# A change to a kernel

A Trainium2 kernel in raw Bass. Each change is traced through the code before it is run; then its result is given, and at the end why.

## The inputs

From the reference program:

~~~python
D_MODEL = 1024
BATCH = 1
SEQ = 2048
DEPTH = 1
DEC_BATCH = 8
DEC_SEQ = 16
PAST_LEN = 128
CHUNK = 64
D_MIX = D_MODEL
D_A = D_MIX // 2
D_B = D_MIX - D_A
N_GROUPS_A = 4
GROUP_DIM_A = D_A // N_GROUPS_A
GMLP_CHUNK = 128
N_HEADS_B = 8
HEAD_DIM_B = D_B // N_HEADS_B
LEFT_CHUNKS = 8
BAND = (LEFT_CHUNKS + 1) * CHUNK
MAX_REL = 128
N_REL = 2 * MAX_REL + 1
D_IN = 3 * D_A + 4 * D_B
ALPHA = (2 * DEPTH) ** 0.25
BETA = (8 * DEPTH) ** -0.25
LN_EPS = 1e-5
kernel_name = "hybrid_gmlp_bandattn_stream_step"
_drawn_inputs = setup_inputs
def setup_inputs(seed: int = 0) -> dict:
    key = jax.random.key(seed)
    ks = jax.random.split(key, 13)
    kv_past = min(LEFT_CHUNKS * CHUNK, PAST_LEN)
    def nrm(k, shape):
        return jax.random.normal(k, shape, jnp.float32)
    return {
        'x_prompt': nrm(ks[0], (BATCH, SEQ, D_MODEL)),
        'x_sample': nrm(ks[1], (DEC_BATCH, DEC_SEQ, D_MODEL)),
        'cache_k': nrm(ks[2], (DEPTH, DEC_BATCH, kv_past, N_HEADS_B, HEAD_DIM_B)),
        'cache_v': nrm(ks[3], (DEPTH, DEC_BATCH, kv_past, N_HEADS_B, HEAD_DIM_B)),
        'w_in': nrm(ks[4], (DEPTH, D_MODEL, D_IN)) * (D_MODEL ** -0.5),
        'w_sgu': nrm(ks[5], (DEPTH, N_GROUPS_A, GMLP_CHUNK, GMLP_CHUNK)) * (GMLP_CHUNK ** -0.5),
        'b_sgu': 1.0 + 0.1 * nrm(ks[6], (DEPTH, N_GROUPS_A, GMLP_CHUNK)),
        'ln_v_g': 1.0 + 0.1 * nrm(ks[7], (DEPTH, D_A)),
        'ln_v_b': 0.02 * nrm(ks[8], (DEPTH, D_A)),
        'rel_bias': 0.2 * nrm(ks[9], (DEPTH, N_HEADS_B, N_REL)),
        'w_out': nrm(ks[10], (DEPTH, D_MIX, D_MODEL)) * (D_MIX ** -0.5 * BETA),
        'ln_g': 1.0 + 0.1 * nrm(ks[11], (DEPTH, D_MODEL)),
        'ln_b': 0.02 * nrm(ks[12], (DEPTH, D_MODEL)),
    }
def setup_inputs(seed=0):
    import zlib
    import numpy as np
    out = dict(_drawn_inputs(seed))
    spreads = {}
    factors = {'b_sgu': 4.051, 'ln_v_b': 2.957, 'rel_bias': 8.0, 'ln_b': 2.906}
    for name, (base, spread) in spreads.items():
        noise = np.random.default_rng([zlib.crc32(name.encode()), seed]).standard_normal(out[name].shape)
        drawn = base * np.exp(spread * noise) if base else spread * noise
        out[name] = __import__('jax').numpy.asarray(drawn.astype(out[name].dtype))
    for name, factor in factors.items():
        out[name] = (out[name] * factor).astype(out[name].dtype)
    return out
~~~

## The kernel

This version passes the check below. Parts that the changes do not touch are left out, as marked.

~~~python
import numpy as np
import concourse.bass as bass
from concourse import mybir
from contextlib import ExitStack
P = 128
D = 1024
KC = D // P
SEQ = 2048
SB, SN = 8, 16
T = SEQ + SB * SN
TILES = T // P
PTILES = SEQ // P
GRP = 4
HD = 64
HEADS = 8
PAST = 128
SKEYS = PAST + SN
WIN = 640
CLIP = 128
REL = 6 * P
KEEP = 512
NEAR = 320
CHUNKS = [(0, 512), (512, 512), (1024, 384), (1408, 384), (1792, 384)]
NCH = len(CHUNKS)
PIECES = 4
ALPHA = 2.0 ** 0.25
EPS = 1e-5
QSCALE = -(HD ** -0.5)
MASKED = 3.0e38
KR = 6
TAIL = 2
GROUPS = [("z", 0), ("z", 1)] + [("va", g) for g in range(GRP)]
# ... lines 33 to 35 left out
NGROUPS = len(GROUPS)
SINGLE = range(6, 24)
V_FIRST = 24
SLOT = [4, None, 0, 1, 2, 3, 4, 0, 1, 2, 3, 4, 0, 1, 2, 3, 4, 0, 1, 2, 0, 1, 3, 4, 0, 1, 2, 3]
LOADED_BEFORE = [SLOT[:i].count(s) for i, s in enumerate(SLOT)]
LOADS_IN = {i: [i + 2] for i in SINGLE}
LOADS_IN.update({6: [7, 8], 22: [24, 25, 26], 23: [27]})
SPLITS_IN = {(i, 2): [i + 1] for i in SINGLE}
SPLITS_IN.update({(23, 0): [24], (23, 1): [25], (23, 2): [26], (23, 3): [27]})
V_EARLY = 9
def projections():
    events = [("chunk", i, c) for c in range(NCH) for i in range(2)]
    events += [("va", t) for t in range(TILES)]
    events += [("chunk", i, c) for i in SINGLE for c in range(NCH)]
    return events + [("v", t) for t in range(TILES)]
EVENTS = projections()
DONE = {event: n + 1 for n, event in enumerate(EVENTS)}
def banks():
    place, used, chunk = {}, [0] * NCH, 0
    for event in EVENTS:
        if event[0] == "chunk":
            b, chunk = chunk % NCH, chunk + 1
        else:
            b = event[1] % 4 if event[0] == "va" else 1 + 2 * (event[1] % 2)
        place[event] = (b, used[b])
        used[b] += 1
    return place, used
BANK, BANK_USED = banks()
def stores():
    place, count, turn = {}, [0] * 4, 0
    for event in EVENTS:
        if event[0] == "chunk":
            kind = GROUPS[event[1]][0]
            slots = [(turn + j) % 4 for j in range({"u": 0, "q": 2, "k": 2}.get(kind, 1))]
            turn += len(slots)
        elif event[0] == "va":
            slots = [2 + event[1] % 2] + ([0] if event[1] == TILES - 1 else [])
            turn = 0
        else:
            slots = [2 + event[1] % 2]
# ... lines 76 to 79 left out
STAGED, STORES = stores()
OPENING_STORES = [len(range(s, 2 * NCH, 4)) for s in range(4)]
STORES_BEFORE_V = [STORES[0], STORES[1], STAGED["v", 0][0][1], STAGED["v", 1][0][1]]
def counted(kinds):
    out = {}
    for event in EVENTS:
        if event[0] == "chunk" and GROUPS[event[1]][0] in kinds:
            out[event] = len(out) + 1
    return out
HANDED = counted(("z", "za", "q", "k"))
U_COUNT = counted(("u",))
ZA_COUNT = counted(("za",))
STREAM_AFTER = 4
def key_tiles(t):
    return min(t, 4) + 1
def unit_order():
    units = []
    for t in range(PTILES):
        units += [("pair", t, p) for p in range(GRP)]
        if STREAM_AFTER <= t < STREAM_AFTER + SB:
            units.append(("stream", t - STREAM_AFTER, None))
    return units
UNITS = unit_order()
NU = len(UNITS)
PLACE = {(kind, a, b): u for u, (kind, a, b) in enumerate(UNITS)}
def heads_of(u):
    return 2 if UNITS[u][0] == "pair" else 1
def turned_groups(u):
    kind, t, _ = UNITS[u]
    return -(-2 * key_tiles(t) // 4) if kind == "pair" else 2
def before(count):
    out = [0]
    for u in range(NU):
        out.append(out[-1] + count(u))
    return out
HEADS_BEFORE = before(heads_of)
GROUPS_BEFORE = before(turned_groups)
STREAMS_BEFORE = before(lambda u: UNITS[u][0] == "stream")
TILES_BEFORE = before(lambda u: UNITS[u][0] == "pair" and UNITS[u][2] == GRP - 1)
def gate_step(tile):
    return PLACE["pair", tile, GRP - 1] + 2
V_STEPS = 2 * (TILES - V_EARLY)
STEPS = V_STEPS + 4 * TILES
ORDER = [*range(PTILES - 1), PTILES, PTILES - 1]
START = [V_STEPS + 4 * n for n in range(TILES)]
SPLIT = [s - 1 for s in START]
GATED = [gate_step(t) for t in range(PTILES)] + [PLACE["stream", SB - 1, None] + 3]
Y_LOAD = [max(START[max(n - 2, 0)] + 1 - 7 * (n < 2), GATED[ORDER[n]] + 1) for n in range(TILES)]
X_LOAD = [V_STEPS + 1, V_STEPS + 1] + [START[n - 2] + 7 for n in range(2, TILES)]
POOL_TILES = TILES - TAIL
def key_runs(t):
    if t == 2:
        return [(0, 1, 0), (0, 3, P)]
    if t < 4:
        return [(0, t + 1, 0)]
    first = (t - 4) % KR
    n = min(5, KR - first)
    n = 3 if n == 5 else n
    return [(first, n, 512 - n * P), ((first + n) % KR, 5 - n, 512)]
def score_columns(t):
    return (key_runs(t)[0][2], 512 if t == 2 else key_tiles(t) * P)
def skewed(s_skew, heads, queries, past, keys):
    first = WIN - 1 - past
    flat = s_skew.rearrange("h i m -> h (i m)")[heads, first:first + queries * REL]
    return flat.rearrange("h (i m) -> i h m", m=REL)[:, :, 0:keys]
def hybrid_stream_step(nc, x, x_t, w_all, w_o, w_sgu, b_sgu, ln_v_g, ln_v_b, rel_rev, ln_g, ln_b,
                       cache_k, cache_v, y_out, v_all, k_tail, gv_out):
    f32, f32r = mybir.dt.float32, mybir.dt.float32r
    ALU = mybir.AluOpType
    ACT = mybir.ActivationFunctionType
    ctx = ExitStack()
    with ctx:
        def dram(name, shape, dt=f32):
            return nc.dram_tensor(name, shape, dt).ap()
        def sem(name):
            return ctx.enter_context(nc.semaphore(name))
# ... lines 156 to 163 left out
        def at(name, offset, shape, dt=f32):
            return nc.alloc_sbuf_tensor_at(name, [P, *shape], dt, offset=base + offset)
# ... lines 166 to 187 left out
        qs, ks = at("qs", here, [GRP, P]), at("ks", here + 2048, [GRP, P])
        ident = at("ident", here + 4096, [P])
        here += 4096 + 512
        minus_half, eps, far = at("minus_half", here, [1]), at("eps", here + 32, [1]), at("far", here + 64, [1])
        stats_v, mv_v, rstd_v = at("stats_v", here + 96, [6]), at("mv_v", here + 128, [2]), at("rstd_v", here + 160, [1])
        here += 192
        slab = ctx.enter_context(nc.sbuf_tensor("slab", [P, (here + base - nc.sbuf_base) // 4], f32))
        q = [at(f"q{s}", x_at[0] + 4096 * s, [2 * GRP, P], f32r) for s in range(2)]
        k = at("k", x_at[0] + 8192, [2 * GRP, KR * P], f32r)
        bias = at("bias", x_at[1], [2 * NEAR + HEADS * NEAR])
        prob = [at(f"prob{s}", x_at[1] + 12800 + 2560 * s, [WIN]) for s in range(4)]
        z = [at(f"z{s}", x_at[1] + 23040 + 2048 * s, [GRP, P]) for s in range(2)]
        pt = [at("pt0", x_at[1] + 27136, [10, P]), at("pt1", u_at, [10, P])]
        low, den, rden = (at(name, x_at[1] + 32256 + 64 * j, [4]) for j, name in enumerate(("low", "den", "rden")))
        stats_o = at("stats_o", x_at[1] + 32448, [12])
        mv = [at(f"mv_o{s}", x_at[1] + 32512 + 64 * s, [2]) for s in range(2)]
        rstd = [at(f"rstd_o{s}", x_at[1] + 32640 + 64 * s, [1]) for s in range(2)]
        v = [at(f"v{s}", a, [512]) for s, a in enumerate((mixb_at, mixb_at + 2048, wt_at, wt_at + 2048, u_at + 5120, kf_at))]
        wo_h = [at("wo_h0", x_at[2], [KC, 512], f32r), at("wo_h1", x_at[4], [KC, 512], f32r)]
        yr = [at(f"yr{s}", x_at[2] + 16384 + 4096 * s, [KC, P]) for s in range(2)]
        wo_l = [at("wo_l0", x_at[3], [KC, 512], f32r), at("wo_l1", ring_at, [KC, 512], f32r)]
        wo_raw = [at("wo_raw0", x_at[3], [KC, 512]), at("wo_raw1", ring_at, [KC, 512])]
        yh = [at(f"yh{s}", x_at[3 + s] + 16384, [KC, P], f32r) for s in range(2)]
        yl = [at(f"yl{s}", x_at[3 + s] + 20480, [KC, P], f32r) for s in range(2)]
        r = [at(f"r{s}", ring_at + 16384 + 4096 * s, [D]) for s in range(2)]
        gain, offset = at("gain", ring_at + 24576, [D]), at("offset", ring_at + 28672, [D])
        kt = at("kt", ring_at + 32768, [GRP, SKEYS])
        vc = at("vc", ring_at + 35072, [512])
        zs = at("zs", ring_at + 37120, [GRP, P])
        sbias = at("sbias", ring_at + 39168, [SKEYS])
        qd = at("qd", ring_at + 39744, [GRP, 2 * SN])
        so = at("so", ring_at + 40256, [P])
        ysb = at("ysb", st_at + 4096, [GRP, P])
        vnew = at("vnew", st_at + 6144, [512])
        s_ps = [ctx.enter_context(nc.psum_tensor(f"s_ps{h}", [P, 1024], f32)) for h in range(2)]
        pt_ps = [ctx.enter_context(nc.psum_tensor(f"pt_ps{e}", [P, 4, P], f32)) for e in range(2)]
        o_ps = ctx.enter_context(nc.psum_tensor("o_ps", [P, 512], f32))
        out_ps = ctx.enter_context(nc.psum_tensor("out_ps", [P, 512], f32))
        bank = [s_ps[0][:, 0:512], s_ps[0][:, 512:1024], s_ps[1][:, 0:512], s_ps[1][:, 512:1024],
                pt_ps[0][:].rearrange("p g t -> p (g t)")]
        mix_ps = [o_ps, out_ps]
        const_ready = sem("const_ready")
        zeroed = sem("zeroed")
        par_loaded = sem("par_loaded")
        blocks_loaded = sem("blocks_loaded")
        lnv_loaded = sem("lnv_loaded")
        bss_ready = sem("bss_ready")
        rel_loaded = sem("rel_loaded")
        rel_filled = sem("rel_filled")
        rel_shifted = sem("rel_shifted")
        rel_stored = sem("rel_stored")
        x_loaded = [sem(f"x_loaded{m}") for m in range(PIECES * NCH)]
        xh_done = sem("xh_done")
        x_split = sem("x_split")
        w_loaded = [sem(f"w_loaded{s}") for s in range(6)]
        wh_done = sem("wh_done")
        w_ready = sem("w_ready")
        proj_done = sem("proj_done")
# ... lines 246 to 277 left out
        turned = sem("turned")
        pt_copied = sem("pt_copied")
# ... lines 280 to 305 left out
        def w_high(i):
            return big_w[:, 0] if SLOT[i] is None else ring[:, SLOT[i], 0]
        def w_low(i):
            return big_w[:, 1] if SLOT[i] is None else ring[:, SLOT[i], 1]
        def w_raw(i):
            return big_raw[:] if SLOT[i] is None else raw[SLOT[i]][:]
        def piece(m):
            c, k0 = m // PIECES, 2 * (m % PIECES)
            return c, (slice(None), slice(k0, k0 + 2), slice(None))
        def slot(unit, h):
            return (HEADS_BEFORE[unit] + h) % 4
        def out_bank(half):
            step = START[half // 2] + 2 * (half % 2)
            return s_ps[0][:, 0:512] if step > NU and half % 2 else out_ps[:]
        def out_free(half):
            step = START[half // 2] + 2 * (half % 2)
            return half - 1 if step > NU + 2 else half
        block = ctx.enter_context(nc.Block())
        @block.sync
        def _(sp):
            for m in range(PIECES * NCH):
                c, held = piece(m)
                t0, n = CHUNKS[c]
                sp.dma_start(x_raw[c][held], x_t[:, held[1], t0:t0 + n]).then_inc(x_loaded[m], 16)
            def store_chunk(i, c):
                kind, g = GROUPS[i]
# ... lines 332 to 350 left out
            def load_mixb(m):
                g, c = divmod(m, NCH)
                t0, n = CHUNKS[c]
                sp.dma_start(mixb[m % 2][:, 0:n], s_mix[g, :, t0:t0 + n]).then_inc(mixb_loaded[m % 2], 16)
            sp.dma_start(wt[:], w_sgu).then_inc(par_loaded, 16)
            sp.wait_ge(zeroed, 1)
            for b in range(SB):
                sp.dma_start(wts[b * SN:(b + 1) * SN, :, b * SN:(b + 1) * SN],
                             w_sgu[0:SN, :, 0:SN]).then_inc(blocks_loaded, 16)
            sp.dma_start(kf[0:HEADS, 0:2 * CLIP + 1], rel_rev).then_inc(rel_loaded, 16)
            for c in range(NCH):
# ... lines 362 to 397 left out
            def store_v(t):
                (s, _), (b, used) = STAGED["v", t][0], BANK["v", t]
                sp.wait_ge(evac[b], used + 1)
                sp.dma_start(v_all[t * P:t * P + P, :], st[s][:]).then_inc(st_stored[s], 16)
            def load_qk(t):
                at_t = slice(t * P, t * P + P)
                sp.dma_start(q[t % 2][:].bitcast(f32), s_q[:, :, :, at_t].rearrange("a g c t -> c (a g) t")).then_inc(qk_loaded[t % 2], 16)
                sp.dma_start(k[:, :, t % KR * P:t % KR * P + P].bitcast(f32),
                             s_k[:, :, :, at_t].rearrange("a g c t -> c (a g) t")).then_inc(qk_loaded[t % 2], 16)
            def load_v(t):
                s, before = STAGED["v", t][0]
                sp.wait_ge(st_stored[s], 16 * (before + 1))
                sp.dma_start(v[t % KR][:], v_all[t * P:t * P + P, :]).then_inc(v_loaded[t % 2], 16)
            def load_z(t):
                sp.dma_start(z[t % 2][:], s_z[:, :, t * P:t * P + P].rearrange("g c t -> c g t")).then_inc(z_loaded[t % 2], 16)
            def load_y(n):
                tile = ORDER[n]
                if n >= 2:
                    sp.wait_ge(y_split, n - 1)
                if tile < PTILES:
                    sp.wait_ge(st_stored[tile % 2], 16 * (STORES[tile % 2] + tile // 2 + 1))
                else:
                    sp.wait_ge(ys_stored, 16)
                sp.dma_start(yr[n % 2][:], s_y[:, :, tile * P:tile * P + P].rearrange("k c t -> c k t")).then_inc(y_loaded[n % 2], 16)
            def load_x(n):
                if n >= 2:
                    sp.wait_ge(r_stored[n % 2], 16 * (n // 2))
                sp.dma_start(r[n % 2][:], x[ORDER[n] * P:ORDER[n] * P + P, :]).then_inc(r_loaded[n % 2], 16)
            def load_wo(j):
                h, k0 = j // 4, 2 * (j % 4)
                sp.dma_start(wo_raw[h][:, k0:k0 + 2, :], w_o[h, :, k0:k0 + 2, :]).then_inc(wo_loaded[j], 16)
            def load_keys(b):
                sp.dma_start(kt[:, :, 0:PAST], cache_k[b, :, :, :]).then_inc(k_loaded, 16)
            def load_values(b):
                sp.dma_start(vc[:], cache_v[b, :, :]).then_inc(vs_loaded, 16)
                sp.dma_start(vnew[0:SN, :], v_all[SEQ + b * SN:SEQ + b * SN + SN, :]).then_inc(vs_loaded, 16)
            for t in range(V_EARLY):
                store_v(t)
# ... lines 436 to 451 left out
            for step in range(STEPS + 4):
# ... lines 453 to 478 left out
                if step == V_STEPS:
# ... lines 480 to 486 left out
                    for h in range(HEADS):
                        src = skewed(s_skew, slice(h, h + 1), SN, PAST, SKEYS)[:, 0, :]
                        sp.dma_start(sbias[h * SN:(h + 1) * SN, :], src).then_inc(sbias_loaded, 16)
                    sp.dma_start(zs[:], s_z[:, :, SEQ:T].rearrange("g c t -> c g t")).then_inc(zs_loaded, 16)
                    sp.dma_start(gain[:], ln_g.partition_broadcast(P)).then_inc(ln_loaded, 16)
# ... lines 492 to 522 left out
        def _(pool):
            nc.gpsimd.memset(minus_half[:], -0.5).then_inc(const_ready, 1)
            nc.gpsimd.memset(eps[:], EPS).then_inc(const_ready, 1)
            nc.gpsimd.memset(ident[:], 1.0).then_inc(const_ready, 1)
            nc.gpsimd.memset(wts[:], 0.0).then_inc(zeroed, 1)
            nc.gpsimd.memset(rel[:], 0.0).then_inc(rel_filled, 1)
# ... lines 529 to 531 left out
            for m, held, need in ((wt, par_loaded, 16), (wts, blocks_loaded, 16 * SB)):
                pool.wait_ge(held, need)
                nc.gpsimd.affine_select(out=m[:], in_=m[:], compare_op=ALU.is_ge, fill=0.0, base=0,
                                        pattern=[[0, GRP], [1, P]], channel_multiplier=-1).then_inc(const_ready, 1)
# ... lines 536 to 551 left out
            pool.wait_ge(far_ready, 1)
            nc.gpsimd.memset(bias[HD:P, 0:HD], MASKED).then_inc(far_ready, 1)
            pool.wait_ge(far_ready, 2)
            nc.gpsimd.memset(bias[:, 384:512], MASKED).then_inc(far_ready, 1)
# ... lines 556 to 559 left out
            def split_wo(j):
                h, k0 = j // 4, 2 * (j % 4)
                held = (slice(None), slice(k0, k0 + 2), slice(None))
                pool.wait_ge(wo_loaded[j], 16)
                nc.gpsimd.tensor_copy(wo_h[h][held], wo_raw[h][held]).then_inc(wo_high, 1)
                pool.wait_ge(wo_high, j + 1)
                nc.gpsimd.tensor_tensor(wo_l[h][held], wo_raw[h][held], wo_h[h][held].bitcast(f32),
                                        ALU.subtract).then_inc(wo_done, 1)
# ... lines 568 to 588 left out
        def _(act):
            def load_w(i):
                s = 5 if SLOT[i] is None else SLOT[i]
                act.dma_start(w_raw(i), w_all[i, :, :, :]).then_inc(w_loaded[s], 16)
            def high(i):
                s = 5 if SLOT[i] is None else SLOT[i]
                act.wait_ge(w_loaded[s], 16 * (LOADED_BEFORE[i] + 1))
                nc.scalar.activation(w_high(i), w_raw(i), ACT.Copy).then_inc(wh_done, 1)
            def x_high(c):
                for m in range(PIECES * c, PIECES * (c + 1)):
                    _, held = piece(m)
                    act.wait_ge(x_loaded[m], 16)
                    nc.scalar.activation(xh[c][held], x_raw[c][held], ACT.Copy).then_inc(xh_done, 1)
            def chunk(i, c):
                kind, g = GROUPS[i]
                event = ("chunk", i, c)
                t0, n = CHUNKS[c]
                (b, _), src = BANK[event], bank[BANK[event][0]][:, 0:n]
                act.wait_ge(proj_done, DONE[event])
                if kind == "u":
                    if g > 0:
                        act.wait_ge(ya_full, (g - 1) * NCH + c + 1)
                    elif c == 0:
                        act.wait_ge(vn_ready, TILES)
                    elif c == 2:
                        act.wait_ge(mixed, TILES)
                    nc.scalar.activation(u[:, t0:t0 + n], src, ACT.Gelu).then_inc(evac[b], 1)
                    return
                s, stored = STAGED[event][0]
                if stored:
                    act.wait_ge(st_stored[s], 16 * stored)
                if kind in ("z", "za"):
                    nc.scalar.activation(st[s][:, 0:n], src, ACT.Tanh, scale=0.5).then_inc(handed, 1)
                    return
                scale = QSCALE if kind == "q" else 1.0
                if kind == "q" and c == NCH - 1:
                    nc.scalar.activation(qs[:, g, :], src[:, 256:384], ACT.Copy, scale=scale)
                if kind == "k" and c == NCH - 2:
                    if g:
                        act.wait_ge(kf_stored, 16 * g)
                    else:
                        act.wait_ge(rel_stored, 32)
                    nc.scalar.activation(kf[:, 0:256], src[:, 128:384], ACT.Copy).then_inc(kf_full, 1)
                if kind == "k" and c == NCH - 1:
                    nc.scalar.activation(ks[:, g, :], src[:, 256:384], ACT.Copy)
                    nc.scalar.activation(kf[:, 256:640], src, ACT.Copy).then_inc(kf_full, 1)
                nc.scalar.activation(st[s][:, 0:n].bitcast(f32r), src, ACT.Copy, scale=scale).then_inc(handed, 1)
            def copy_v(t):
                (s, stored), (b, _) = STAGED["v", t][0], BANK["v", t]
                act.wait_ge(proj_done, DONE["v", t])
                act.wait_ge(st_stored[s], 16 * stored)
                nc.scalar.activation(st[s][:], bank[b], ACT.Copy).then_inc(evac[b], 1)
            load_w(0)
            load_w(1)
# ... lines 643 to 656 left out
            for t in range(TILES):
                b, _ = BANK["va", t]
                act.wait_ge(proj_done, DONE["va", t])
                if t == 0:
                    load_w(6)
                if t < 2:
                    act.wait_ge(st_stored[t], 16 * OPENING_STORES[t])
                else:
                    act.wait_ge(mix_done, t - 1)
                nc.scalar.activation(st[t % 2][:], bank[b], ACT.Gelu).then_inc(evac[b], 1)
                if t == 3:
                    high(6)
            for i in SINGLE:
                for c in range(NCH):
                    chunk(i, c)
                    if c == 0:
                        for n in LOADS_IN[i]:
                            load_w(n)
                    for n in SPLITS_IN.get((i, c), []):
                        high(n)
            for t in range(V_EARLY):
                copy_v(t)
            def copy_turned(unit, e):
                kind, t, _ = UNITS[unit]
                group = GROUPS_BEFORE[unit] + e
                act.wait_ge(turned, group + 1)
                if unit == 1 and e == 0:
                    act.wait_ge(ya_full, GRP * NCH)
                if kind == "stream":
                    rows = PAST if e == 0 else SN
                    nc.scalar.activation(pt[unit % 2][0:rows, e, :], pt_ps[group % 2][0:rows, 0, :], ACT.Copy).then_inc(pt_copied, 1)
                else:
                    m = min(4, 2 * key_tiles(t) - 4 * e)
                    nc.scalar.activation(pt[unit % 2][:, 4 * e:4 * e + m, :], pt_ps[group % 2][:, 0:m, :],
                                         ACT.Copy).then_inc(pt_copied, 1)
            def exponent(unit, h):
                kind, t, _ = UNITS[unit]
                n = score_columns(t)[1] if kind == "pair" else SKEYS
                s = slot(unit, h)
                act.wait_ge(biased, HEADS_BEFORE[unit] + h + 1)
                nc.scalar.activation(prob[s][:, 0:n], prob[s][:, 0:n], ACT.Exp, bias=low[:, s:s + 1], scale=-1.0,
                                     accum_out=den[:, s:s + 1]).then_inc(expd, 1)
            def y_high_part(n):
                if n >= 2:
                    act.wait_ge(out_done, 2 * n - 2)
                act.wait_ge(y_loaded[n % 2], 16 * (n // 2 + 1))
                nc.scalar.activation(yh[n % 2][:], yr[n % 2][:], ACT.Copy).then_inc(y_high, 1)
            for step in range(STEPS):
                if 2 <= step < NU + 2 and UNITS[step - 2][0] == "stream":
                    act.wait_ge(weighed, step - 1)
                    nc.scalar.activation(so[:], o_ps[:, 0:P], ACT.Copy).then_inc(so_kept, 1)
                groups = turned_groups(step - 1) if 1 <= step <= NU else 0
                for e in range(min(2, groups)):
                    copy_turned(step - 1, e)
                if step < NU:
                    for h in range(heads_of(step)):
                        exponent(step, h)
                if groups > 2:
                    copy_turned(step - 1, 2)
                if step < V_STEPS and step % 2 == 1:
                    copy_v(V_EARLY + step // 2)
                if step in SPLIT:
                    y_high_part(SPLIT.index(step))
        @block.vector
        def _(dve):
            def low_part(i):
                dve.wait_ge(wh_done, i + 1)
                nc.vector.tensor_tensor(w_low(i), w_raw(i), w_high(i).bitcast(f32),
                                        ALU.subtract).then_inc(w_ready, 1)
            def x_low(c):
                for m in range(PIECES * c, PIECES * (c + 1)):
                    _, held = piece(m)
                    dve.wait_ge(xh_done, m + 1)
                    nc.vector.tensor_tensor(xl[c][held], x_raw[c][held], xh[c][held].bitcast(f32),
                                            ALU.subtract).then_inc(x_split, 1)
            def chunk(i, c):
                kind, g = GROUPS[i]
                event = ("chunk", i, c)
                t0, n = CHUNKS[c]
                b, used = BANK[event]
                src = bank[b][:, 0:n]
                if kind == "u":
                    return
                s = STAGED[event][0][0]
                held = st[s][:, 0:n]
                dve.wait_ge(handed, HANDED[event])
                if kind in ("z", "za"):
                    nc.vector.scalar_tensor_tensor(out=held, in0=held, scalar=1.0, in1=src, op0=ALU.add,
                                                   op1=ALU.mult).then_inc(evac[b], 1)
                if kind == "za":
                    dve.wait_ge(evac[b], used + 1)
                    dve.wait_ge(u_mixed, ZA_COUNT[event])
                    nc.vector.scalar_tensor_tensor(out=held, in0=held, scalar=0.5, in1=u[:, t0:t0 + n],
                                                   op0=ALU.mult, op1=ALU.mult).then_inc(ya_full, 1)
                if kind in "qk":
# ... lines 752 to 777 left out
            for b in range(SB):
                nc.vector.tensor_copy(bss[:, :, b * SN:(b + 1) * SN], bs[:, :, 0:SN]).then_inc(bss_ready, 1)
            def mix_bias(t):
                s, stored = STAGED["va", t][0]
                dve.wait_ge(mix_done, t + 1)
                if stored:
                    dve.wait_ge(st_stored[s], 16 * stored)
                if t == TILES - 1:
                    dve.wait_ge(bss_ready, SB)
                b_t = bs if t < PTILES else bss
                nc.vector.tensor_tensor(st[s][:].rearrange("p (g t) -> p g t", g=GRP),
                                        mix_ps[t % 2][:].rearrange("p (g t) -> p g t", g=GRP), b_t[:],
                                        ALU.add).then_inc(mixed, 1)
# ... lines 791 to 817 left out
            def add_bias(unit, h):
# ... lines 819 to 832 left out
                nc.vector.tensor_tensor_reduce(out=out, in0=src, in1=b, scale=1.0, scalar=MASKED, op0=ALU.add,
                                               op1=ALU.min, accum_out=low[:, s:s + 1]).then_inc(biased, 1)
            def add_stream_bias(unit):
                s = slot(unit, 0)
                dve.wait_ge(sbias_loaded, 16 * HEADS)
                dve.wait_ge(scored, HEADS_BEFORE[unit] + 1)
                dve.nop(nofuse=True)
                nc.vector.tensor_tensor_reduce(out=prob[s][:, 0:SKEYS], in0=s_ps[0][:, 0:SKEYS], in1=sbias[:], scale=1.0,
                                               scalar=MASKED, op0=ALU.add, op1=ALU.min,
                                               accum_out=low[:, s:s + 1]).then_inc(biased, 1)
            def normalise(unit, h):
                kind, t, _ = UNITS[unit]
                lo, n = (P if t == 2 else 0, score_columns(t)[1]) if kind == "pair" else (0, SKEYS)
                s, count = slot(unit, h), HEADS_BEFORE[unit] + h + 1
                dve.wait_ge(expd, count)
                nc.vector.reciprocal(rden[:, s:s + 1], den[:, s:s + 1]).then_inc(rden_ready, 1)
                dve.wait_ge(rden_ready, count)
                nc.vector.tensor_scalar(prob[s][:, lo:n], prob[s][:, lo:n], rden[:, s:s + 1], None,
                                        ALU.mult).then_inc(normed, 1)
            def gate(t):
                dve.wait_ge(z_loaded[t % 2], 16 * (t // 2 + 1))
                dve.wait_ge(st_stored[t % 2], 16 * (STORES[t % 2] + t // 2))
                dve.wait_ge(weighed, PLACE["pair", t, GRP - 1] + 1)
                nc.vector.scalar_tensor_tensor(out=st[t % 2][:].rearrange("p (g t) -> p g t", g=GRP),
                                               in0=o_ps[:].rearrange("p (g t) -> p g t", g=GRP), scalar=0.5,
                                               in1=z[t % 2][:], op0=ALU.mult, op1=ALU.mult).then_inc(gated, 1)
            def place_stream(b):
                at_b = slice(b * SN, b * SN + SN)
                if b == 0:
                    dve.wait_ge(qd_zero, 1)
                else:
                    dve.wait_ge(scored, HEADS_BEFORE[PLACE["stream", b - 1, None]] + 1)
                nc.vector.tensor_copy(kt[:, :, PAST:SKEYS], ks[:, :, at_b]).then_inc(q_ready, 1)
                nc.vector.tensor_copy(qd[0:HD, :, 0:SN], qs[0:HD, :, at_b]).then_inc(q_ready, 1)
                nc.vector.tensor_copy(qd[HD:P, :, SN:2 * SN], qs[HD:P, :, at_b]).then_inc(q_ready, 1)
            def gate_stream(b):
                at_b = slice(b * SN, b * SN + SN)
                dve.wait_ge(zs_loaded, 16)
                if b == 0:
                    dve.wait_ge(st_stored[2], 16 * STORES[2])
                dve.wait_ge(so_back, b + 1)
                o = o_ps[:, P:2 * P].rearrange("p (g t) -> p g t", g=GRP)
                for h in range(2):
                    rows = slice(HD * h, HD * h + HD)
                    nc.vector.scalar_tensor_tensor(out=ysb[rows, :, at_b], in0=o[rows, :, SN * h:SN * h + SN],
                                                   scalar=0.5, in1=zs[rows, :, at_b], op0=ALU.mult,
                                                   op1=ALU.mult).then_inc(ys_ready, 1)
            def residual(n, h):
                at_h = slice(512 * h, 512 * h + 512)
                if h == 0:
                    dve.wait_ge(r_loaded[n % 2], 16 * (n // 2 + 1))
                dve.wait_ge(out_done, 2 * n + h + 1)
                nc.vector.scalar_tensor_tensor(out=r[n % 2][:, at_h], in0=r[n % 2][:, at_h], scalar=ALPHA,
                                               in1=out_bank(2 * n + h), op0=ALU.mult, op1=ALU.add).then_inc(out_read, 1)
                dve.wait_ge(out_read, 2 * n + h + 1)
                nc.vector.bn_stats(stats_o[:, 6 * h:6 * h + 6], r[n % 2][:, at_h]).then_inc(half_stats, 1)
            def moments(n):
                if n >= 2:
                    dve.wait_ge(rstd_ready, n - 1)
                    dve.wait_ge(centred, min(n - 1, POOL_TILES))
                dve.wait_ge(half_stats, 2 * n + 2)
                dve.nop(nofuse=True)
                nc.vector.bn_aggr(mv[n % 2][:], stats_o[:]).then_inc(mv_ready, 1)
            def finish(n):
                dve.wait_ge(ln_loaded, 32)
                dve.wait_ge(mv_ready, n + 1)
                nc.vector.scalar_tensor_tensor(out=r[n % 2][:], in0=r[n % 2][:], scalar=mv[n % 2][:, 0:1], in1=gain[:],
                                               op0=ALU.subtract, op1=ALU.mult).then_inc(last_centred, 1)
                dve.wait_ge(last_centred, n - POOL_TILES + 1)
                dve.wait_ge(rstd_ready, n + 1)
                for part in range(2):
                    at_d = slice(D // 2 * part, D // 2 * (part + 1))
                    nc.vector.scalar_tensor_tensor(out=r[n % 2][:, at_d], in0=r[n % 2][:, at_d], scalar=rstd[n % 2][:],
                                                   in1=offset[:, at_d], op0=ALU.mult, op1=ALU.add).then_inc(last_ready, 1)
# ... lines 907 to 936 left out
        def _(pe):
            def project_chunk(i, c):
# ... lines 939 to 945 left out
                for kc in range(KC):
                    if i == 0 and kc % 2 == 0:
                        pe.wait_ge(x_split, PIECES * c + kc // 2 + 1)
                    for a, (w, xx) in enumerate(((w_high(i), xh[c]), (w_high(i), xl[c]), (w_low(i), xh[c]))):
                        last = nc.tensor.matmul(bank[b][:, 0:width], w[:, kc, :], xx[:, kc, :],
                                                start=kc == 0 and a == 0, stop=kc == KC - 1 and a == 2)
                last.then_inc(proj_done, 1)
            def project_tile(kind, t, k0, k1):
                b, used = BANK[kind, t]
# ... lines 955 to 966 left out
                if k1 == KC:
                    last.then_inc(proj_done, 1)
            def mix(t):
                if t == 0:
                    pe.wait_ge(const_ready, 6)
                pe.wait_ge(vn_ready, t + 1)
                if t >= 2:
                    pe.wait_ge(mixed, t - 1)
                for g in range(GRP):
                    last = nc.tensor.matmul(mix_ps[t % 2][:, g * P:(g + 1) * P], st[t % 2][:, g * P:(g + 1) * P],
                                            (wt if t < PTILES else wts)[:, g, :], start=True, stop=True)
                last.then_inc(mix_done, 1)
            for c in range(NCH):
                for i in range(2):
# ... lines 981 to 993 left out
            def scores(unit):
                _, t, p = UNITS[unit]
                if p == 0:
                    pe.wait_ge(qk_loaded[t % 2], 32 * (t // 2 + 1))
                if unit == 0:
                    for b in (0, 2):
                        pe.wait_ge(evac[b], BANK_USED[b])
                if (t, p) == (4, 0):
                    for b in (1, 3):
                        pe.wait_ge(evac[b], BANK_USED[b])
                if unit > 0:
                    pe.wait_ge(biased, HEADS_BEFORE[unit])
                runs = key_runs(t)
                for first, count, at_c in runs:
                    for i, (a, c) in enumerate(((0, 0), (0, 1), (1, 0))):
                        for h in range(2):
                            rows = slice(HD * h, HD * h + HD)
                            last = nc.tensor.matmul(s_ps[h][:, at_c:at_c + count * P], q[t % 2][rows, a * GRP + p, :],
                                                    k[rows, c * GRP + p, first * P:(first + count) * P],
                                                    start=i == 0, stop=i == 2)
                            if i == 2 and first == runs[-1][0] and at_c == runs[-1][2]:
                                last.then_inc(scored, 1)
            def stream_scores(unit):
                b = UNITS[unit][1]
                pe.wait_ge(k_loaded, 16 * (b + 1))
                pe.wait_ge(q_ready, 3 * (b + 1))
                pe.wait_ge(biased, HEADS_BEFORE[unit])
                for p in range(GRP):
                    last = nc.tensor.matmul(s_ps[0][2 * SN * p:2 * SN * (p + 1), 0:SKEYS], qd[:, p, :], kt[:, p, :],
                                            start=True, stop=True)
                last.then_inc(scored, 1)
            def turn(unit, e):
                kind, t, _ = UNITS[unit]
                group = GROUPS_BEFORE[unit] + e
                pe.wait_ge(normed, HEADS_BEFORE[unit + 1])
                if group >= 2:
                    pe.wait_ge(pt_copied, group - 1)
                elif group == 0:
                    pe.wait_ge(evac[4], BANK_USED[4])
                if kind == "stream":
                    held = prob[slot(unit, 0)][:, 0:PAST] if e == 0 else prob[slot(unit, 0)][:, PAST:SKEYS]
                    rows = PAST if e == 0 else SN
                    nc.tensor.transpose(pt_ps[group % 2][0:rows, 0, :], held, ident[:]).then_inc(turned, 1)
                    return
                lo = P if t == 2 else 0
                for i in range(4 * e, min(4 * e + 4, 2 * key_tiles(t))):
                    b, h = i // 2, i % 2
                    last = nc.tensor.transpose(pt_ps[group % 2][:, i - 4 * e, :],
                                               prob[slot(unit, h)][:, lo + b * P:lo + (b + 1) * P], ident[:])
                last.then_inc(turned, 1)
            def sums_free(unit):
                kind, t, p = UNITS[unit]
                if kind == "stream" or p == 0:
                    if TILES_BEFORE[unit]:
                        pe.wait_ge(gated, TILES_BEFORE[unit])
                    else:
                        pe.wait_ge(mixed, TILES)
                    if STREAMS_BEFORE[unit]:
                        pe.wait_ge(ys_ready, 2 * STREAMS_BEFORE[unit])
            def weigh(unit):
                kind, t, p = UNITS[unit]
                pe.wait_ge(pt_copied, GROUPS_BEFORE[unit] + min(2, turned_groups(unit)))
                sums_free(unit)
                if kind == "stream":
                    pe.wait_ge(vs_loaded, 32 * (t + 1))
                    for src, vals in ((pt[unit % 2][:, 0, :], vc), (pt[unit % 2][0:SN, 1, :], vnew)):
                        n = PAST if vals is vc else SN
                        for g in range(GRP):
                            cols = slice(2 * SN * g, 2 * SN * (g + 1))
                            last = nc.tensor.matmul(o_ps[cols, 0:P], src[:, cols], vals[0:n, g * P:(g + 1) * P],
                                                    start=vals is vc, stop=vals is vnew, skip_group_check=True,
                                                    tile_position=(0, 2 * SN * g))
                    last.then_inc(weighed, 1)
                    return
                nk = key_tiles(t)
                if p == 0:
                    pe.wait_ge(v_loaded[t % 2], 16 * (t // 2 + 1))
                for b in range(nk):
                    if b == 4:
                        pe.wait_ge(pt_copied, GROUPS_BEFORE[unit + 1])
                    for h in range(2):
                        last = nc.tensor.matmul(o_ps[64 * h:64 * h + 64, p * P:(p + 1) * P],
                                                v[(t + 1 - nk + b) % KR][:, p * P + 64 * h:p * P + 64 * h + 64],
                                                pt[unit % 2][:, 2 * b + h, :], start=b == 0, stop=b == nk - 1,
                                                skip_group_check=True)
                last.then_inc(weighed, 1)
            def turn_back(b):
                pe.wait_ge(so_kept, b + 1)
                nc.tensor.transpose(o_ps[:, P:2 * P], so[:], ident[:]).then_inc(so_back, 1)
            def project_out(n, h, c0, c1):
                if h == 0 and c0 == 0:
                    pe.wait_ge(y_split, n + 1)
                if n == 0:
                    pe.wait_ge(wo_done, 4 * h + c1 // 2)
                half = 2 * n + h
                if c0 == 0:
                    if half:
                        pe.wait_ge(out_read, out_free(half))
                    else:
                        pe.wait_ge(mixed, TILES)
                for c in range(c0, c1):
                    for a, (y, w) in enumerate(((yh, wo_h), (yh, wo_l), (yl, wo_h))):
                        last = nc.tensor.matmul(out_bank(half), y[n % 2][:, c, :], w[h][:, c, :],
                                                start=c == 0 and a == 0, stop=c == KC - 1 and a == 2)
                if c1 == KC:
                    last.then_inc(out_done, 1)
            def quarter(step):
                if step < V_STEPS:
                    k0 = 4 * (step % 2)
                    project_tile("v", V_EARLY + step // 2, k0, k0 + 4)
                else:
                    n, j = divmod(step - V_STEPS, 4)
                    project_out(n, j // 2, 4 * (j % 2), 4 * (j % 2) + 4)
            for step in range(STEPS):
                if step < NU:
                    if UNITS[step][0] == "stream":
                        stream_scores(step)
                    else:
                        scores(step)
                groups = turned_groups(step - 1) if 1 <= step <= NU else 0
                for e in range(min(2, groups)):
                    turn(step - 1, e)
                if 2 <= step < NU + 2 and UNITS[step - 2][0] == "stream":
                    turn_back(UNITS[step - 2][1])
                quarter(step)
                if groups > 2:
                    turn(step - 1, 2)
                if 1 <= step <= NU:
                    weigh(step - 1)
def lay_out(x_prompt, x_sample, cache_k, cache_v, w_in, w_sgu, b_sgu, ln_v_g, ln_v_b, rel_bias, w_out, ln_g, ln_b):
    c = np.ascontiguousarray
    w_in, w_out = np.asarray(w_in)[0], np.asarray(w_out)[0]
    x = np.concatenate([np.asarray(x_prompt).reshape(SEQ, D), np.asarray(x_sample).reshape(SB * SN, D)])
    base = {"u": 0, "va": 512, "za": 1024, "q": 1536, "k": 2048, "v": 2560, "z": 3072}
    groups = [w_in[:, base[kind] + g * P:base[kind] + g * P + P] for kind, g in GROUPS]
    w_all = np.stack([g.reshape(KC, P, P).transpose(1, 0, 2) for g in groups])
    return {
        "x": c(x),
        "x_t": c(x.T.reshape(KC, P, T).transpose(1, 0, 2)),
        "w_all": c(w_all),
        "w_o": c(w_out.reshape(KC, P, 2, 512).transpose(2, 1, 0, 3)),
        "w_sgu": c(np.asarray(w_sgu)[0].transpose(2, 0, 1)), "b_sgu": c(np.asarray(b_sgu).reshape(-1)),
        "ln_v_g": c(np.asarray(ln_v_g)[0]), "ln_v_b": c(np.asarray(ln_v_b)[0]),
        "rel_rev": c(np.asarray(rel_bias)[0][:, ::-1]),
        "ln_g": c(np.asarray(ln_g)[0]), "ln_b": c(np.asarray(ln_b)[0]),
        "cache_k": c(np.asarray(cache_k).reshape(SB, PAST, GRP, P).transpose(0, 3, 2, 1)),
        "cache_v": c(np.asarray(cache_v).reshape(SB, PAST, HEADS * HD)),
    }
def kernel(x_prompt, x_sample, cache_k, cache_v, w_in, w_sgu, b_sgu, ln_v_g, ln_v_b, rel_bias, w_out, ln_g, ln_b):
# ... lines 1143 to 1147 left out
    args = {n: nc.dram_tensor(n, a.shape, mybir.dt.from_np(a.dtype), kind="ExternalInput").ap()
            for n, a in arrays.items()}
    outs = {"y_out": (T, D), "v_all": (T, HEADS * HD), "k_tail": (GRP, P, T - SEQ + KEEP), "gv_out": (SB * SN, 512)}
    for n, shape in outs.items():
        args[n] = nc.dram_tensor(n, shape, mybir.dt.float32, kind="ExternalOutput").ap()
    hybrid_stream_step(nc, **args)
    r = run_bass_kernel_spmd(nc, [arrays], core_ids=[0]).results[0]
    y, v, k, gv = r["y_out"], r["v_all"], r["k_tail"], r["gv_out"]
    k = k.reshape(HEADS * HD, T - SEQ + KEEP).T
    heads = (HEADS, HD)
    return (y[:SEQ].reshape(1, SEQ, D), y[SEQ:].reshape(SB, SN, D),
# ... lines 1159 to 1162 left out
~~~

## The check

Each version is built for the chip and then run in the instruction-level simulator with its race detector on. The run must end, and the outputs must be finite and agree with the reference within bounds. A version can fail by a data race, a semaphore race, a deadlock, NaN or inf, wrong values, a read of memory that it has not written, or a refusal by the build. The simulator fills memory that was never written with NaN and refuses most reads of bytes that still belong to an earlier tile.

## Change 1, to the kernel above

~~~diff
--- before.py
+++ after.py
@@ -1038,8 +1038,9 @@
                 lo = P if t == 2 else 0
                 for i in range(4 * e, min(4 * e + 4, 2 * key_tiles(t))):
                     b, h = i // 2, i % 2
-                    last = nc.tensor.transpose(pt_ps[group % 2][:, i - 4 * e, :],
-                                               prob[slot(unit, h)][:, lo + b * P:lo + (b + 1) * P], ident[:])
+                    for rows in (slice(0, HD), slice(HD, P)):
+                        last = nc.tensor.transpose(pt_ps[group % 2][:, i - 4 * e, rows],
+                                                   prob[slot(unit, h)][rows, lo + b * P:lo + (b + 1) * P], ident[rows, rows])
                 last.then_inc(turned, 1)
             def sums_free(unit):
                 kind, t, p = UNITS[unit]
~~~

### Trace

1. One hunk, in `turn`, pair branch. Each 128x128 `nc.tensor.transpose` of a `prob` block becomes two, over `rows` = 0:64 and 64:128. Input: `prob[slot][rows, 128 columns]`, shape [64, 128]. Identity: `ident[rows, rows]`, [64, 64]. Output: `pt_ps[group % 2][:, i - 4*e, rows]`, [128, 64]. Touched: the two `pt_ps` banks, `prob`, `ident`; the `turned` increment stays on `last`.

2. Do the shapes and values agree? By the Trainium skill (TensorE: Matmul & The Clock Gate), a transpose is `out = in.T @ identity`. For the first half, in.T is [128, 64], times [64, 64] gives [128, 64], written to query columns 0:64. The second half gives columns 64:128. `ident[64:128, 64:128]` is a diagonal block, so it is again an identity if `ident` is one; the line that turns the 1.0 memset into a diagonal is left out, but the full transpose needed the same matrix. Operands both start at partition 0, or both at 64, which are legal row starts. The values are right if each write lands.

3. Are the bytes covered? For t = 0, `key_tiles` = 1, group e = 0: i runs 0, 1, so columns 0:64 and 64:128 of slots 0 and 1 are written, then `copy_turned` reads m = min(4, 2) = 2 slots. For t = 4, 10 blocks in groups of 4, 4, 2: the last e = 2 has i = 8, 9. For t = 2, lo = 128 and b up to 2, so columns 128:512 of `prob` are read, 384 columns for 3 key tiles. Every slot read is filled by both halves; nothing is left unwritten.

4. Does the semaphore count move? `last.then_inc(turned, 1)` is outside both loops, one increment per group, matching `act.wait_ge(turned, group + 1)`. `last` is the second half of the last block. The skill states that matmuls complete in program order, so the earlier ones are finished too. The waits `normed`, `pt_copied` and `evac[4]` still stand before the first write. No deadlock or semaphore race follows.

5. Do start flags destroy anything? Each half clears has_written bits for the bank, but nothing accumulates in `pt_ps`, and the data of the other half is not cleared. That closes.

6. What orders the two halves on the array? The input of the first sits in partitions 0-63, so it occupies row groups 0 and 1; the second sits in 64-127, row groups 2 and 3. The row position comes from the operands' start partition, so these are two row tiles, (0, 0) and (64, 0). Both outputs span all 128 partitions of the same `pt_ps[group % 2]`: [P, 4, P] f32 is 2048 bytes, exactly one bank. The halves are adjacent on the TensorE queue with no wait between them.

7. Is queue order enough? The skill describes matmuls in distinct row groups as running concurrently, starting about 4 ns apart. The PSUM page warns that different row tiles must not access the same bank at the same time, that software must synchronize them, and that two such writes of one tiling mode into one bank and quadrant raise PSUM_COLLISION. Disjoint columns do not help, since the rule goes by bank and quadrant. At unit 0, group 0, the sequence is i=0 low, i=0 high, i=1 low, i=1 high: four writes alternating row tiles in one bank of 64 columns each, beyond the "4 fp32 columns" where error 1004 was measured.

8. Is the printed kernel elsewhere exposed the same way? In `scores`, h = 0 and h = 1 use row halves, but write `s_ps[0]` and `s_ps[1]`, different banks. In `weigh`, h selects output partitions 64h, hence column tiles, over the full contraction of 128 rows. Stream `weigh` places column tiles with row position 0. So row tiles sharing a bank are new here.

9. Remaining: the stream branch of `turn` is unchanged, and the reader side is guarded by `turned`, so PE against ACT stays ordered. Ranking: the single fault is two unordered row-tile writes into one `pt_ps` bank, met at step 1 with the first pair, and repeated for every pair. Wrong values would be only a consequence. The forecast is a PSUM bank conflict, reported as a data race.

Verdict before the run: it fails with a data race (chance of passing: 17 in 100).

### Result

The version failed with a data race.

~~~text
PsumBankConflict: PSUM bank conflict (core 0): PE WRITE(pt_ps0) and the earlier PE WRITE(pt_ps0) both use PSUM bank 4, partitions 0-31, and nothing orders them: the earlier instruction is PE instruction #3117 and engine PE is only synchronized with PE instructions through #3098. PSUM collision: two Tensor Engine matmuls from different row tiles (stationary operands at SBUF partitions 0 and 64, tiling mode 64x128) write the same PSUM bank quadrant (partitions 0-127 and 0-127) without ordering. The PE array runs different row tiles of one tiling mode concurrently; on trn2 this is NRT error 1004 (PSUM_COLLISION) at 4 or more fp32 columns per matmul and silently wrong sums at 1-2 columns.
Prior Instruction I-7733 :  PE Matmult wait:S[evac4]>=20 out=[dt.float32@pt_ps0_set:[[512, 128], [1, 64]]] in=[dt.float32@ident_89_set:[[128, 64], [1, 64]], dt.float32@prob0_100_set:[[640, 64], [1, 128]]] start_tensor_calc=True stop_tensor_calc=True is_transpose=True tile_size=(64, 128) tile_position=(0, 0) 
Current Instruction I-7734 :  PE Matmult out=[dt.float32@pt_ps0_set+64:[[512, 128], [1, 64]]] in=[dt.float32@ident_89_set+8256:[[128, 64], [1, 64]], dt.float32@prob0_100_set+40960:[[640, 64], [1, 128]]] start_tensor_calc=True stop_tensor_calc=True is_transpose=True tile_size=(64, 128) tile_position=(64, 0) 
~~~

## Trying a fix

Steps 6 and 7 found this fault. I-7733 writes `pt_ps0` from row tile (0, 0) and I-7734 from (64, 0), both in bank 4. PE is synchronized only through #3098, short of #3117, so the second half needs a completion wait on the first.

~~~diff
--- before.py
+++ after.py
@@ -277,4 +277,5 @@
         normed = sem("normed")
         turned = sem("turned")
+        half_turned = sem("half_turned")
         pt_copied = sem("pt_copied")
         weighed = sem("weighed")
@@ -1037,7 +1038,10 @@
                     return
                 lo = P if t == 2 else 0
-                for i in range(4 * e, min(4 * e + 4, 2 * key_tiles(t))):
-                    b, h = i // 2, i % 2
-                    for rows in (slice(0, HD), slice(HD, P)):
+                for part, rows in enumerate((slice(0, HD), slice(HD, P))):
+                    if part:
+                        last.then_inc(half_turned, 1)
+                        pe.wait_ge(half_turned, group - 2 * STREAMS_BEFORE[unit] + 1)
+                    for i in range(4 * e, min(4 * e + 4, 2 * key_tiles(t))):
+                        b, h = i // 2, i % 2
                         last = nc.tensor.transpose(pt_ps[group % 2][:, i - 4 * e, rows],
                                                    prob[slot(unit, h)][rows, lo + b * P:lo + (b + 1) * P], ident[rows, rows])
~~~

All low halves of a group now complete before its first high half, and `pt_copied` still separates reuses of a bank. The new count skips the two groups of each stream unit, because only pair groups increment `half_turned`; it ends at 168. Each increment precedes its wait on the PE queue, so no deadlock follows. The remaining risks are the semaphore total and a fault the first one hid; both look small. Chance of passing: 90 in 100.

The patched version passed the check.

The run confirms that one wait per group clears the conflict and that the halves give right values; the patched version was not run on a chip. The patch cures the fault. It keeps the split but gives up overlap between a group's row halves. "The second half needs a completion wait on the first" is too narrow: a separate PSUM bank for each row half would also do, and would keep that overlap.

## Why change 1 failed

By the PSUM page of the Trainium skill, different row tiles must not access one bank at the same time, and software has to order them. The array may run them concurrently, so neither queue order nor disjoint columns protect them. Before change 1, one full-height transpose wrote each block, so no second row tile wrote a `pt_ps` bank. A chip would be harmed: the writes have 64 fp32 columns. This kernel was not run on one.

The trace in hindsight. The forecast of the failing version was right; steps 6 and 7 decided it.

Step 5 overstates one thing: `pt_ps[0]` is also `bank[4]`, where `project_chunk` accumulates. The wait on `evac[4]` puts the transposes after those sums are read, so its conclusion stands. Step 8 holds: `scores` puts its two row halves in `s_ps[0]` and `s_ps[1]`.

Step 2's values rest on a left-out line that makes `ident` diagonal. The failing run stopped at the conflict; the patched version keeps the same operands and output slices, and its pass bears those values out.

To carry over. When one full-height TensorE transpose or matmul is split by input partitions into row tiles of one tiling mode whose outputs share a 32-partition quadrant, check that each row tile writes its own PSUM bank or that a completion wait or an explicit drain separates them; disjoint columns and queue order are not enough.
